# A change to a kernel

A Trainium2 kernel in Tile for eight cores. Each change is traced through the code before it is run; then its result is given, and at the end why.

## The inputs

From the reference program:

~~~python
D_MODEL = 2048
BATCH = 1
SEQ = 256
DEPTH = 2
ROPE_THETA = 10000.0
NORM_EPS = 1e-6
RET_HEADS = 8
RET_DK = D_MODEL // 32
RET_DV = D_MODEL // 16
RET_CHUNK = 128
CONV_WIDTH = D_MODEL // 2
CONV_K = 3
DIFF_HEADS = 8
DIFF_HEAD_DIM = D_MODEL // (2 * DIFF_HEADS)
ATTN_BLOCK = 128
FFN_HIDDEN = -(-8 * D_MODEL // (3 * 256)) * 256
RET_QK = RET_HEADS * RET_DK
RET_V = RET_HEADS * RET_DV
HYB_IN = 2 * RET_QK + 2 * RET_V + 3 * CONV_WIDTH
HYB_CAT = RET_V + CONV_WIDTH
DIFF_QKV = 2 * DIFF_HEADS * 2 * DIFF_HEAD_DIM + DIFF_HEADS * 2 * DIFF_HEAD_DIM
DIFF_CAT = DIFF_HEADS * 2 * DIFF_HEAD_DIM
N_EVEN = (DEPTH + 1) // 2
N_ODD = DEPTH // 2
kernel_name = "hybrid_retention_shortconv_diffattn_swiglu"
_drawn_inputs = setup_float32
def setup_float32(seed: int = 0) -> dict:
    key = jax.random.key(0)
    ks = jax.random.split(key, 18)
    nrm = jax.random.normal
    f32 = jnp.float32
    def gain(k, shape):
        return 1.0 + 0.02 * nrm(k, shape, f32)
    return {
        "x": nrm(ks[0], (BATCH, SEQ, D_MODEL), f32),
        "norm_mix": gain(ks[1], (DEPTH, D_MODEL)),
        "norm_ffn": gain(ks[2], (DEPTH, D_MODEL)),
        "hyb_w_in": nrm(ks[3], (N_EVEN, D_MODEL, HYB_IN), f32) * D_MODEL ** -0.5,
        "hyb_conv_w": nrm(ks[4], (N_EVEN, CONV_K, CONV_WIDTH), f32) * CONV_K ** -0.5,
        "hyb_w_out": nrm(ks[5], (N_EVEN, HYB_CAT, D_MODEL), f32) * HYB_CAT ** -0.5,
        "diff_w_qkv": nrm(ks[6], (N_ODD, D_MODEL, DIFF_QKV), f32) * D_MODEL ** -0.5,
        "diff_q_norm": gain(ks[7], (N_ODD, DIFF_HEAD_DIM)),
        "diff_k_norm": gain(ks[8], (N_ODD, DIFF_HEAD_DIM)),
        "diff_lambda_q1": 0.1 * nrm(ks[9], (N_ODD, DIFF_HEAD_DIM), f32),
        "diff_lambda_k1": 0.1 * nrm(ks[10], (N_ODD, DIFF_HEAD_DIM), f32),
        "diff_lambda_q2": 0.1 * nrm(ks[11], (N_ODD, DIFF_HEAD_DIM), f32),
        "diff_lambda_k2": 0.1 * nrm(ks[12], (N_ODD, DIFF_HEAD_DIM), f32),
        "diff_subln": gain(ks[13], (N_ODD, 2 * DIFF_HEAD_DIM)),
        "diff_w_out": nrm(ks[14], (N_ODD, DIFF_CAT, D_MODEL), f32) * DIFF_CAT ** -0.5,
        "ffn_w_gate": nrm(ks[15], (DEPTH, D_MODEL, FFN_HIDDEN), f32) * D_MODEL ** -0.5,
        "ffn_w_up": nrm(ks[16], (DEPTH, D_MODEL, FFN_HIDDEN), f32) * D_MODEL ** -0.5,
        "ffn_w_down": nrm(ks[17], (DEPTH, FFN_HIDDEN, D_MODEL), f32) * FFN_HIDDEN ** -0.5,
    }
def setup_float32(seed=0):
    import zlib
    import numpy as np
    out = dict(_drawn_inputs(seed))
    spreads = {}
    factors = {'norm_ffn': 3.062,
     'diff_q_norm': 5.393,
     'diff_k_norm': 5.447,
     'diff_lambda_q1': 3.565,
     'diff_subln': 26.984,
     'diff_lambda_q2': 2.738}
    for name, (base, spread) in spreads.items():
        noise = np.random.default_rng([zlib.crc32(name.encode()), seed]).standard_normal(out[name].shape)
        drawn = base * np.exp(spread * noise) if base else spread * noise
        out[name] = __import__('jax').numpy.asarray(drawn.astype(out[name].dtype))
    for name, factor in factors.items():
        out[name] = (out[name] * factor).astype(out[name].dtype)
    return out
def setup_inputs():
    return {k: jnp.asarray(v).astype(jnp.bfloat16) for k, v in setup_float32(0).items()}
~~~

## The kernel

This version passes the check below.

~~~python
import math
import numpy as np
import concourse.bass as bass
from concourse import mybir
BF = mybir.dt.bfloat16
F32 = mybir.dt.float32
H = mybir.dt.float16
AF = mybir.ActivationFunctionType
OP = mybir.AluOpType
ALL = [list(range(8))]
EPS = 1e-6
D = 2048
HID = 704
LAMBDA_INIT = 0.8 - 0.6 * math.exp(-0.3)
def input_shard_spec():
    c8 = ("core_a", "core_b", "hbm")
    return {
        "norm_ffn": (None, c8),
        "hyb_conv_w": (None, None, c8),
        "hyb_w_out": (None, None, c8),
        "diff_w_out": (None, None, c8),
        "ffn_w_gate": (None, None, c8),
        "ffn_w_up": (None, None, c8),
        "ffn_w_down": (None, None, c8),
    }
def _rope(dim):
    inv = 10000.0 ** (-np.arange(0, dim, 2, dtype=np.float32) / dim)
    ang = np.arange(256, dtype=np.float32)[:, None] * inv[None, :]
    return np.cos(ang).T, np.sin(ang).T
def _constants():
    c = {}
    c0, s0 = _rope(64)
    one = np.concatenate([c0, c0], 0)
    ones = np.concatenate([s0, s0], 0)
    k = 64 ** -0.5
    c1, s1 = _rope(128)
    c["tab"] = np.concatenate(
        [
            np.concatenate([one, one * k], 0),
            np.concatenate([ones, ones * k], 0),
        ],
        1,
    )
    c["tab1"] = np.concatenate([np.concatenate([c1, c1], 0), np.concatenate([s1, -s1], 0)], 1)
    rot0 = np.zeros((128, 128), np.float32)
    for b in (0, 64):
        for i in range(32):
            rot0[b + 32 + i, b + i] = -1.0
            rot0[b + i, b + 32 + i] = 1.0
    ident = np.eye(128, dtype=np.float32)
    q = np.arange(128)
    cmask = np.where(q[None, :] <= q[:, None], 0.0, -1e30).astype(np.float32)
    c["mats"] = np.concatenate([ident, rot0, cmask, np.full((128, 128), 1 / 128.0, np.float32),
                                np.full((128, 128), 1 / 256.0, np.float32)], 1)
    dec = np.zeros((8, 128, 256), np.float64)
    for h in range(8):
        lg = math.log(1.0 - 2.0 ** (-5.0 - h))
        dist = (q[None, :] - q[:, None]).astype(np.float64)
        dec[h, :, 0:128] = np.exp(lg * (dist + 128))
        dec[h, :, 128:256] = np.where(dist >= 0, np.exp(lg * np.maximum(dist, 0)), 0.0)
    c["dec"] = dec.astype(np.float32)
    return c
def kernel(tc, ins, outs):
    import ml_dtypes
    nc = tc.nc
    bf = ml_dtypes.bfloat16
    C = _constants()
    tab_d = nc.inline_tensor(C["tab"].astype(np.float32), name="c_tab")
    tab1_d = nc.inline_tensor(C["tab1"].astype(np.float32), name="c_tab1")
    mats_d = nc.inline_tensor(C["mats"].astype(bf), name="c_mats")
    dec_d = nc.inline_tensor(C["dec"].astype(np.float32), name="c_dec")
    idf_d = nc.inline_tensor(np.eye(128, dtype=np.float32), name="c_idf")
    out = outs[0]
    V, S, PE, G = nc.vector, nc.scalar, nc.tensor, nc.gpsimd
    pid = nc.sync.partition_id()
    gpid = nc.gpsimd.partition_id()
    SYNC = mybir.DependencyInfo(mybir.DependencyClass.Sync, mybir.DependencyReason.DATA)
    with (
        tc.sbuf_pool(name="cst", bufs=1) as cst,
        tc.sbuf_pool(name="wgt", bufs=1) as wgt,
        tc.sbuf_pool(name="xch", bufs=1) as xch,
        tc.sbuf_pool(name="wk", bufs=2) as wk,
        tc.psum_pool(name="pa", bufs=6) as pa,
        tc.psum_pool(name="ps", bufs=2) as psm,
    ):
        def acc(name="acc"):
            return pa.tile([128, 512], F32, tag="acc", name=name)
        def sm(name="sm"):
            return psm.tile([128, 512], F32, tag="sm", name=name)
        S.preload_act_table_set("natural_log_exp_and_others")
        epsc = cst.tile([128, 1], F32, name="epsc")
        V.memset(epsc[:], EPS)
        def rsq(o, i, scale=1.0):
            n = i.shape[0]
            S.activation(o, i, AF.Ln, bias=epsc[0:n, :], scale=scale)
            S.activation(o, o, AF.Exp, scale=-0.5)
        def silu(o, t, e):
            S.activation(e, t, AF.Exp, scale=-1.0)
            V.tensor_scalar(e, e, 1.0, None, OP.add)
            V.reciprocal(e, e)
            V.tensor_tensor(o, t, e, OP.mult)
        cat = [xch.tile([128, 8, 2, 128], H, name=f"cat{h}") for h in range(2)]
        xg = [xch.tile([128, 8, 2, 128], H, name=f"xg{h}") for h in range(2)]
        act = [xch.tile([128, 8, 6, 128], H, name=f"act{h}") for h in range(2)]
        act_s = [xch.tile([128, 6, 128], H, name=f"acts{h}") for h in range(2)]
        cat_s = [xch.tile([128, 2, 128], H, name=f"cats{h}") for h in range(2)]
        xg_s = [xch.tile([128, 2, 128], H, name=f"xgs{h}") for h in range(2)]
        st_r = [xch.tile([8, 128], F32, name=f"str{h}") for h in range(2)]
        st_s = [xch.tile([1, 128], F32, name=f"sts{h}") for h in range(2)]
        fin = [cat[h][:].rearrange("p r m t -> p r (m t)").bitcast(BF) for h in range(2)]
        fin_s = [xch.tile([128, 256], BF, name=f"fins{h}") for h in range(2)]
        w_in = wgt.tile([128, 16, 768], BF, name="w_in")
        w_qkv = w_in
        w_o = [wgt.tile([128, 16, 256], BF, name=f"w_o{l}") for l in range(2)]
        w_gu = wgt.tile([128, 16, 2 * HID], BF, name="w_gu")
        w_d = wgt.tile([128, 8, 6, 256], BF, name="w_d")
        hist = []
        def wdma(o, i):
            ins_ = nc.sync.dma_start(out=o, in_=i)
            hist.append(ins_)
            if len(hist) > 3:
                tc.add_manual_dep(ins_.ins, hist[-4].ins.name, SYNC, reason="dma window")
            return ins_
        def load_gu(l):
            up = ins["ffn_w_up"][l].rearrange("(k p) f -> p k f", p=128)
            wdma(w_gu[:, :, 704:768], up[:, :, 640:704])
            for k in range(0, 16, 2):
                wdma(w_gu[:, k:k + 2, 0:704],
                     ins["ffn_w_gate"][l, k * 128:(k + 2) * 128, :].rearrange("(k p) f -> p k f", p=128))
                wdma(w_gu[:, k:k + 2, 768:1408], up[:, k:k + 2, 0:640])
        def load_d(l):
            for r in range(8):
                b = r * HID
                wdma(w_d[:, r, 0:5, :], ins["ffn_w_down"][l, b:b + 640, :].rearrange("(j p) c -> p j c", p=128))
            wdma(w_d[0:64, :, 5, :],
                 ins["ffn_w_down"][l].rearrange("(r h) c -> h r c", r=8)[640:704, :, :])
        def load_o(l):
            for k in range(0, 16, 8):
                wdma(w_o[l][:, k:k + 8, :],
                     ins["hyb_w_out" if l == 0 else "diff_w_out"][0, k * 128:(k + 8) * 128, :].rearrange("(k p) f -> p k f", p=128))
        flat = [act[h][:].rearrange("p r j t -> p (r j t)") for h in range(2)]
        xn = [flat[h][:, 0:D].bitcast(BF) for h in range(2)]
        xs = [flat[h][:, D:2 * D] for h in range(2)]
        wdma(xn[0], ins["x"][0, 0:128, :])
        vecs = cst.tile([33, 128], BF, name="vecs")
        mats = cst.tile([128, 5, 128], BF, name="mats")
        tab = cst.tile([128, 2, 256], F32, name="tab")
        tab1 = cst.tile([128, 2, 256], F32, name="tab1")
        dec = cst.tile([128, 256], F32, name="dec")
        idf = cst.tile([128, 128], F32, name="idf")
        G.dma_start(out=mats[:], in_=mats_d[:, :].rearrange("p (a f) -> p a f", a=5))
        G.dma_start(out=vecs[0:16, :], in_=ins["norm_mix"][0].rearrange("(k p) -> k p", p=128))
        for i, (a, b) in enumerate(((0, 16), (1, 20))):
            G.dma_start(out=vecs[b:b + 2, :], in_=ins["norm_ffn"][a].rearrange("(k p) -> k p", p=128))
        G.dma_start(out=vecs[18:20, :], in_=ins["norm_mix"][1, bass.ds(gpid * 256, 256)].rearrange("(k p) -> k p", p=128))
        G.dma_start(out=vecs[22:25, :], in_=ins["hyb_conv_w"][0])
        G.dma_start(out=vecs[25:26, :], in_=ins["diff_q_norm"][:, :])
        G.dma_start(out=vecs[26:27, :], in_=ins["diff_k_norm"][:, :])
        G.dma_start(out=vecs[27:29, :], in_=ins["diff_subln"][0].rearrange("(k p) -> k p", p=128))
        for i, nm in enumerate(("diff_lambda_q1", "diff_lambda_k1", "diff_lambda_q2", "diff_lambda_k2")):
            G.dma_start(out=vecs[29 + i:30 + i, :], in_=ins[nm][:, :])
        G.dma_start(out=tab[:], in_=tab_d[:, :].rearrange("p (a f) -> p a f", a=2))
        G.dma_start(out=tab1[:], in_=tab1_d[:, :].rearrange("p (a f) -> p a f", a=2))
        G.dma_start(out=dec[:], in_=dec_d[bass.ds(gpid, 1), :, :].rearrange("a p f -> p (a f)"))
        G.dma_start(out=idf[:], in_=idf_d[:, :])
        xown = wk.tile([128, 2, 256], BF, name="xown", bufs=1)
        G.dma_start(out=xown[:], in_=ins["x"][0, :, bass.ds(gpid * 256, 256)].rearrange("(h p) c -> p h c", p=128))
        wi = ins["hyb_w_in"][0]
        wq = ins["diff_w_qkv"][0]
        def win(base, n, dst):
            kk = 16 if n == 64 else 8
            for k in range(0, 16, kk):
                wdma(w_in[:, k:k + kk, dst:dst + n],
                     wi[k * 128:(k + kk) * 128, bass.ds(pid * n + base, n)].rearrange("(k p) f -> p k f", p=128))
        win(0, 64, 0)
        win(512, 64, 64)
        win(1024, 128, 128)
        wdma(xn[1], ins["x"][0, 128:256, :])
        win(4096, 128, 256)
        win(5120, 128, 384)
        win(2048, 128, 512)
        win(3072, 128, 640)
        load_o(0)
        load_gu(0)
        load_d(0)
        idh = cst.tile([128, 128], H, name="idh")
        V.tensor_copy(idh[:], mats[:, 0, :])
        ident, ROT0, cmask, on128, on256 = (mats[:, i, :] for i in range(5))
        C0, S0 = (tab[:, i, :] for i in range(2))
        C1, S1 = (tab1[:, i, :] for i in range(2))
        on8 = cst.tile([8, 128], F32, name="on8")
        V.memset(on8[:], 1.0 / D)
        oncol = cst.tile([128, 1], BF, name="oncol")
        V.memset(oncol[:], 1.0)
        onf = cst.tile([128, 128], F32, name="onf")
        V.memset(onf[:], 1.0)
        uT = cst.tile([128, 258], F32, name="uT")
        V.memset(uT[:, 0:2], 0.0)
        for h in range(2):
            V.memset(act_s[h][64:128, 5, :], 0.0)
        vp = psm.tile([128, 1024], BF, tag="sm", name="vp")
        PE.transpose(vp[:, 0:33], vecs[0:33, :], ident[0:33, 0:33])
        vec = cst.tile([128, 33], F32, name="vec")
        V.tensor_copy(vec[:], vp[:, 0:33])
        g_mix0 = vec[:, 0:16]
        lprod = cst.tile([128, 2], F32, name="lprod")
        V.tensor_tensor(lprod[:, 0:1], vec[:, 29:30], vec[:, 30:31], OP.mult)
        V.tensor_tensor(lprod[:, 1:2], vec[:, 31:32], vec[:, 32:33], OP.mult)
        lps = sm("lps")
        PE.matmul(lps[:, 0:2], lhsT=onf[:], rhs=lprod[:], start=True, stop=True)
        lexp = cst.tile([128, 2], F32, name="lexp")
        S.activation(lexp[:], lps[:, 0:2], AF.Exp)
        nlam = cst.tile([128, 1], F32, name="nlam")
        V.tensor_tensor(nlam[:], lexp[:, 1:2], lexp[:, 0:1], OP.subtract)
        V.tensor_scalar(nlam[:], nlam[:], -LAMBDA_INIT, None, OP.add)
        subg = cst.tile([128, 2], F32, name="subg")
        V.tensor_scalar(subg[:], vec[:, 27:29], 1.0 - LAMBDA_INIT, None, OP.mult)
        xres = [cst.tile([128, 2, 128], F32, name=f"xres{h}") for h in range(2)]
        for h in range(2):
            xp = psm.tile([128, 1024], BF, tag="sm", name="xp")
            for m in range(2):
                PE.transpose(xp[:, m * 128:(m + 1) * 128], xown[:, h, m * 128:(m + 1) * 128], ident)
            V.tensor_copy(xres[h][:], xp[:, 0:256].rearrange("p (m t) -> p m t", m=2))
        with tc.collective(
            replica_groups=ALL, sems=30,
            shared_outs=[t[:] for t in (*cat, *xg, *act, *st_r)],
        ) as cc:
            sems = list(cc.sems)
            def bcast(dst, src, pat):
                sem = sems.pop()
                inc = cc.remote_dma_broadcast_einops(dst, src, remote_sem=sem, repeat=pat)
                cc.wait_inc(sem, inc, acquire=[dst])
            def prep(h):
                sq = flat[h][:, 2 * D:3 * D].bitcast(BF)
                ss = wk.tile([128, 1], F32, tag="t8", bufs=12, name="ssx")
                S.activation(sq, xn[h], AF.Square, accum_out=ss[:])
                rs = wk.tile([128, 1], F32, tag="t8", bufs=12, name="rsx")
                rsq(rs[:], ss[:], 1.0 / D)
                V.tensor_scalar(xs[h], xn[h], rs[:], None, OP.mult)
                for c in range(2):
                    tp = psm.tile([128, 8, 128], H, tag="sm", name="tp")
                    for j in range(8):
                        k = c * 8 + j
                        PE.transpose(tp[:, j, :], xs[h][:, k * 128:(k + 1) * 128], idh[:])
                    V.tensor_tensor(
                        xg[h][:, c * 4:(c + 1) * 4, :, :].rearrange("p r m t -> p (r m) t"), tp[:],
                        g_mix0[:, c * 8:(c + 1) * 8].unsqueeze(2).to_broadcast([128, 8, 128]), OP.mult)
            def kt(buf, k):
                return buf[:, k // 2, k % 2, :]
            kr0 = cst.tile([64, 256], H, name="kr0")
            v0 = [cst.tile([128, 128], H, name=f"v0_{h}") for h in range(2)]
            def stage_a0(h):
                t0 = h * 128
                p_qk = acc("p_qk")
                for k in range(16):
                    PE.matmul(p_qk[:, 0:128], lhsT=w_in[:, k, 0:128], rhs=kt(xg[h], k), start=k == 0, stop=k == 15)
                p_v = acc("p_v")
                for k in range(16):
                    PE.matmul(p_v[:, 0:128], lhsT=kt(xg[h], k), rhs=w_in[:, k, 128:256], start=k == 0, stop=k == 15)
                qk = wk.tile([128, 128], H, tag="t256", bufs=8, name="qk")
                S.copy(qk[:], p_qk[:, 0:128])
                S.copy(v0[h][:], p_v[:, 0:128])
                p_r = sm("p_r")
                PE.matmul(p_r[:, 0:128], lhsT=ROT0, rhs=qk[:], start=True, stop=True)
                t1 = wk.tile([128, 128], F32, tag="t512", bufs=10, name="t1")
                V.tensor_tensor(t1[:], qk[:], C0[:, t0:t0 + 128], OP.mult)
                t2 = wk.tile([128, 128], F32, tag="t512", bufs=10, name="t2")
                V.tensor_tensor(t2[:], p_r[:, 0:128], S0[:, t0:t0 + 128], OP.mult)
                qr = wk.tile([64, 128], H, tag="t256", bufs=8, name="qr")
                V.tensor_tensor(qr[:], t1[0:64, :], t2[0:64, :], OP.add)
                V.tensor_tensor(kr0[:, t0:t0 + 128], t1[64:128, :], t2[64:128, :], OP.add)
                nb = h + 1
                p_s = sm("p_s")
                for j in range(nb):
                    PE.matmul(p_s[:, j * 128:(j + 1) * 128], lhsT=kr0[:, j * 128:(j + 1) * 128], rhs=qr[:], start=True, stop=True)
                inn = wk.tile([128, 256], H, tag="t512", bufs=10, name="inn")
                V.tensor_tensor(inn[:, 0:nb * 128], p_s[:, 0:nb * 128], dec[:, 256 - nb * 128:256], OP.mult)
                p_cx = acc("p_cx")
                for i in range(2):
                    for k in range(16):
                        PE.matmul(p_cx[:, i * 128:(i + 1) * 128], lhsT=w_in[:, k, 256 + i * 128:384 + i * 128], rhs=kt(xg[h], k),
                                  start=k == 0, stop=k == 15)
                p_o = sm("p_o")
                for j in range(nb):
                    PE.matmul(p_o[:, 0:128], lhsT=v0[j][:], rhs=inn[:, j * 128:(j + 1) * 128], start=j == 0, stop=j == nb - 1)
                sq = wk.tile([128, 128], BF, tag="t256", bufs=8, name="sqo")
                S.activation(sq[:], p_o[:, 0:128], AF.Square)
                o_sb = wk.tile([128, 128], F32, tag="t512", bufs=10, name="o_sb")
                V.tensor_copy(o_sb[:], p_o[:, 0:128])
                p_ss = sm("p_ss")
                PE.matmul(p_ss[:, 0:128], lhsT=on128, rhs=sq[:], start=True, stop=True)
                rr = wk.tile([128, 128], F32, tag="t512", bufs=10, name="rr0")
                rsq(rr[:], p_ss[:, 0:128])
                V.tensor_tensor(o_sb[:], o_sb[:], rr[:], OP.mult)
                ccs = wk.tile([128, 128], F32, tag="t512", bufs=10, name="ccs")
                S.copy(ccs[:], p_cx[:, 0:128])
                V.tensor_tensor(uT[:, 2 + t0:130 + t0], ccs[:], p_cx[:, 128:256], OP.mult)
                y = wk.tile([128, 128], F32, tag="t512", bufs=10, name="y")
                V.tensor_scalar(y[:], uT[:, t0:t0 + 128], vec[:, 22:23], None, OP.mult)
                V.scalar_tensor_tensor(y[:], uT[:, 1 + t0:129 + t0], vec[:, 23:24], y[:], OP.mult, OP.add)
                V.scalar_tensor_tensor(y[:], uT[:, 2 + t0:130 + t0], vec[:, 24:25], y[:], OP.mult, OP.add)
                p_g = acc("p_g")
                for i in range(2):
                    for k in range(16):
                        PE.matmul(p_g[:, i * 128:(i + 1) * 128], lhsT=w_in[:, k, 512 + i * 128:640 + i * 128], rhs=kt(xg[h], k),
                                  start=k == 0, stop=k == 15)
                sg = wk.tile([128, 128], F32, tag="t512", bufs=10, name="sg")
                eg = wk.tile([128, 128], F32, tag="t512", bufs=10, name="eg")
                silu(sg[:], p_g[:, 0:128], eg[:])
                V.tensor_tensor(cat_s[h][:, 1, :], y[:], p_g[:, 128:256], OP.mult)
                V.tensor_tensor(cat_s[h][:, 0, :], o_sb[:], sg[:], OP.mult)
                bcast(cat[h][:], cat_s[h][:], "R p k f -> S p R k f")
            def norm_send(h, psum, gc):
                V.tensor_tensor(xres[h][:], xres[h][:], psum, OP.add)
                sq = wk.tile([128, 2, 128], BF, tag="t512", bufs=10, name="sqn")
                S.activation(sq[:], xres[h][:], AF.Square)
                for m in range(2):
                    V.tensor_scalar(xg_s[h][:, m, :], xres[h][:, m, :], vec[:, gc + m:gc + m + 1], None, OP.mult)
                bcast(xg[h][:], xg_s[h][:], "R p k f -> S p R k f")
                p_st = sm("p_st")
                for m in range(2):
                    PE.matmul(p_st[0:1, 0:128], lhsT=oncol[:], rhs=sq[:, m, :], start=m == 0, stop=m == 1)
                S.copy(st_s[h][:], p_st[0:1, 0:128])
                bcast(st_r[h][:], st_s[h][:], "R p f -> S (R p) f")
            def rstd(h):
                p_b = sm("p_b")
                PE.matmul(p_b[:, 0:128], lhsT=on8[:], rhs=st_r[h][:], start=True, stop=True)
                r = wk.tile([128, 128], F32, tag="t512", bufs=10, name="rstd")
                rsq(r[:], p_b[:, 0:128])
                return r
            def stage_b(l, h):
                p = acc("p_b")
                for m in range(2):
                    n = 0
                    for r in range(8):
                        for kk in range(2):
                            wkt = (r + 8 * kk) if l == 0 else (2 * r + kk)
                            PE.matmul(p[:, m * 128:(m + 1) * 128], lhsT=w_o[l][:, wkt, m * 128:(m + 1) * 128],
                                      rhs=cat[h][:, r, kk, :], start=n == 0, stop=n == 15)
                            n += 1
                norm_send(h, p[:, 0:256].rearrange("p (m t) -> p m t", m=2), 16 if l == 0 else 20)
            def stage_c(l, h):
                pg, pu, px = acc("pg"), acc("pu"), acc("px")
                slots = [(pg, i, i * 128) for i in range(4)] + [(pu, i, 768 + i * 128) for i in range(4)]
                slots += [(px, 0, 512), (px, 1, 640), (px, 2, 1280)]
                for k in range(16):
                    for p, i, w in slots:
                        PE.matmul(p[:, i * 128:(i + 1) * 128], lhsT=w_gu[:, k, w:w + 128], rhs=kt(xg[h], k),
                                  start=k == 0 and i == 0, stop=k == 15, skip_group_check=True)
                r = rstd(h)
                rb = r[:].unsqueeze(1).to_broadcast([128, 4, 128])
                v4 = lambda p: p[:].rearrange("p (a f) -> p a f", a=4)
                tg = wk.tile([128, 4, 128], F32, tag="t2k", bufs=7, name="tg")
                V.tensor_tensor(tg[:], v4(pg), rb, OP.mult)
                sg = wk.tile([128, 4, 128], F32, tag="t2k", bufs=7, name="sgc")
                eg = wk.tile([128, 4, 128], F32, tag="t2k", bufs=7, name="egc")
                silu(sg[:], tg[:], eg[:])
                tu = wk.tile([128, 4, 128], F32, tag="t2k", bufs=7, name="tu")
                V.tensor_tensor(tu[:], v4(pu), rb, OP.mult)
                V.tensor_tensor(act_s[h][:, 0:4, :], sg[:], tu[:], OP.mult)
                bcast(act[h][:, :, 0:4, :], act_s[h][:, 0:4, :], "R p k f -> S p R k f")
                tx = wk.tile([128, 3, 128], F32, tag="t2k", bufs=7, name="tx")
                V.tensor_tensor(tx[:], px[:, 0:384].rearrange("p (a f) -> p a f", a=3), rb[:, 0:3, :], OP.mult)
                sx = wk.tile([128, 2, 128], F32, tag="t1k", bufs=6, name="sx")
                ex = wk.tile([128, 2, 128], F32, tag="t1k", bufs=6, name="ex")
                silu(sx[:], tx[:, 0:2, :], ex[:])
                V.tensor_tensor(act_s[h][:, 4, :], sx[:, 0, :], tx[:, 2, :], OP.mult)
                V.tensor_tensor(act_s[h][0:64, 5, :], sx[0:64, 1, :], tx[64:128, 1, :], OP.mult)
                bcast(act[h][:, :, 4:6, :], act_s[h][:, 4:6, :], "R p k f -> S p R k f")
            dk = [(r, j) for r in range(8) for j in range(4)] + [(r, j) for r in range(8) for j in (4, 5)]
            def stage_d0(h):
                p = acc("p_d")
                for n, (r, j) in enumerate(dk):
                    kp = 64 if j == 5 else 128
                    for m in range(2):
                        PE.matmul(p[:, m * 128:(m + 1) * 128], lhsT=w_d[0:kp, r, j, m * 128:(m + 1) * 128],
                                  rhs=act[h][0:kp, r, j, :], start=n == 0 and m == 0, stop=n == 47, skip_group_check=True)
                norm_send(h, p[:, 0:256].rearrange("p (m t) -> p m t", m=2), 18)
            def stage_d1(h):
                p = acc("p_d1")
                for m in range(2):
                    PE.matmul(p[:, m * 128:(m + 1) * 128], lhsT=xres[h][:, m, :], rhs=idf[:], start=m == 0, stop=False, skip_group_check=True)
                for n, (r, j) in enumerate(dk):
                    kp = 64 if j == 5 else 128
                    PE.matmul(p[:, 0:256], lhsT=act[h][0:kp, r, j, :], rhs=w_d[0:kp, r, j, :],
                              start=False, stop=n == 47, skip_group_check=True)
                V.tensor_copy(fin_s[h][:], p[:, 0:256])
                bcast(fin[h], fin_s[h][:], "R p f -> S p R f")
                nc.sync.dma_start(out=out[0, h * 128:(h + 1) * 128, :].rearrange("p (r c) -> p r c", r=8), in_=fin[h])
            kr1 = cst.tile([128, 2, 256], F32, name="kr1")
            v1 = [cst.tile([128, 256], H, name=f"v1_{h}") for h in range(2)]
            scale = 128 ** -0.5
            def stage_a1(h):
                t0 = h * 128
                p_qk, p_v = acc("p_qk1"), acc("p_v1")
                for k in range(16):
                    for i in range(4):
                        PE.matmul(p_qk[:, i * 128:(i + 1) * 128], lhsT=w_qkv[:, k, i * 128:(i + 1) * 128], rhs=kt(xg[h], k),
                                  start=k == 0 and i == 0, stop=k == 15, skip_group_check=True)
                r = rstd(h)
                q4 = p_qk[:].rearrange("p (a f) -> p a f", a=4)
                rb = r[:].unsqueeze(1).to_broadcast([128, 4, 128])
                t = wk.tile([128, 4, 128], F32, tag="t2k", bufs=7, name="tqk")
                V.tensor_tensor(t[:], q4, rb, OP.mult)
                sq = wk.tile([128, 4, 128], BF, tag="t1k", bufs=6, name="sqk")
                S.activation(sq[:], t[:], AF.Square)
                qg = wk.tile([128, 4, 128], F32, tag="t2k", bufs=7, name="qg")
                V.tensor_scalar(qg[:, 0:2, :], t[:, 0:2, :], vec[:, 25:26], None, OP.mult)
                V.tensor_scalar(qg[:, 2:4, :], t[:, 2:4, :], vec[:, 26:27], None, OP.mult)
                for k in range(16):
                    PE.matmul(p_v[:, 0:256], lhsT=kt(xg[h], k), rhs=w_qkv[:, k, 512:768], start=k == 0, stop=k == 15)
                p_rc = sm("p_rc")
                PE.matmul(p_rc[:, 0:1], lhsT=st_r[h][:], rhs=on8[:, 0:1], start=True, stop=True)
                rc = wk.tile([128, 1], F32, tag="t8", bufs=12, name="rc")
                rsq(rc[:], p_rc[:, 0:1])
                S.activation(v1[h][:], p_v[:, 0:256], AF.Copy, scale=rc[:])
                p_ss = sm("p_ss1")
                PE.matmul(p_ss[:], lhsT=on128, rhs=sq[:].rearrange("p a f -> p (a f)"), start=True, stop=True)
                rr = wk.tile([128, 4, 128], F32, tag="t2k", bufs=7, name="rr1")
                rsq(rr[:], p_ss[:].rearrange("p (a f) -> p a f", a=4))
                cb = C1[:, t0:t0 + 128].unsqueeze(1).to_broadcast([128, 4, 128])
                sb = S1[:, t0:t0 + 128].unsqueeze(1).to_broadcast([128, 4, 128])
                u1 = wk.tile([128, 4, 128], F32, tag="t2k", bufs=7, name="u1")
                V.tensor_tensor(u1[:], qg[:], cb, OP.mult)
                u2 = wk.tile([128, 4, 128], F32, tag="t2k", bufs=7, name="u2")
                V.tensor_tensor(u2[0:64], qg[64:128], sb[64:128], OP.mult)
                V.tensor_tensor(u2[64:128], qg[0:64], sb[0:64], OP.mult)
                V.tensor_tensor(u1[:], u1[:], u2[:], OP.add)
                qr = wk.tile([128, 2, 128], F32, tag="t1k", bufs=6, name="qr1")
                V.tensor_tensor(qr[:], u1[:, 0:2, :], rr[:, 0:2, :], OP.mult)
                V.tensor_tensor(kr1[:, :, t0:t0 + 128], u1[:, 2:4, :], rr[:, 2:4, :], OP.mult)
                nk = (h + 1) * 128
                p_s = acc("p_s1")
                for m in range(2):
                    PE.matmul(p_s[:, m * 256:m * 256 + nk], lhsT=qr[:, m, :], rhs=kr1[:, m, 0:nk], start=m == 0, stop=False, skip_group_check=True)
                for m in range(2):
                    PE.matmul(p_s[:, m * 256 + t0:m * 256 + t0 + 128], lhsT=ident, rhs=cmask, start=False, stop=m == 1, skip_group_check=True)
                ps3 = p_s[:].rearrange("p (m k) -> p m k", m=2)
                mx = wk.tile([128, 2], F32, tag="t8", bufs=12, name="mx")
                V.tensor_reduce(mx[:], ps3[:, :, 0:nk], mybir.AxisListType.X, OP.max)
                nm = wk.tile([128, 2], F32, tag="t8", bufs=12, name="nm")
                V.tensor_scalar(nm[:], mx[:], -scale, None, OP.mult)
                pr = wk.tile([128, 2, 256], F32, tag="t2k", bufs=7, name="pr")
                sums = wk.tile([128, 2], F32, tag="t8", bufs=12, name="sums")
                for m in range(2):
                    S.activation(pr[:, m, 0:nk], ps3[:, m, 0:nk], AF.Exp, bias=nm[:, m:m + 1], scale=scale, accum_out=sums[:, m:m + 1])
                ri = wk.tile([128, 2], F32, tag="t8", bufs=12, name="ri")
                V.reciprocal(ri[:], sums[:])
                V.tensor_tensor(ri[:, 1:2], ri[:, 1:2], nlam[:], OP.mult)
                V.tensor_scalar(pr[:, 1, 0:nk], pr[:, 1, 0:nk], ri[:, 1:2], None, OP.mult)
                w = wk.tile([128, 256], H, tag="t512", bufs=10, name="wat")
                V.scalar_tensor_tensor(w[:, 0:nk], pr[:, 0, 0:nk], ri[:, 0:1], pr[:, 1, 0:nk], OP.mult, OP.add)
                p_t = psm.tile([128, 8, 128], H, tag="sm", name="p_t")
                for j in range(h + 1):
                    PE.transpose(p_t[:, j, :], w[:, j * 128:(j + 1) * 128], idh[:])
                wT = wk.tile([128, 2, 128], H, tag="t512", bufs=10, name="wT")
                S.copy(wT[:, 0:h + 1, :], p_t[:, 0:h + 1, :])
                p_o = sm("p_o1")
                for e in range(2):
                    for j in range(h + 1):
                        PE.matmul(p_o[:, e * 128:(e + 1) * 128], lhsT=v1[j][:, e * 128:(e + 1) * 128], rhs=wT[:, j, :],
                                  start=j == 0, stop=j == h)
                o3 = p_o[:, 0:256].rearrange("p (e f) -> p e f", e=2)
                sqo = wk.tile([128, 2, 128], BF, tag="t512", bufs=10, name="sqo1")
                S.activation(sqo[:], o3, AF.Square)
                p_so = sm("p_so")
                for e in range(2):
                    PE.matmul(p_so[:, 0:128], lhsT=on256, rhs=sqo[:, e, :], start=e == 0, stop=e == 1)
                ro = wk.tile([128, 128], F32, tag="t512", bufs=10, name="ro")
                rsq(ro[:], p_so[:, 0:128])
                for e in range(2):
                    V.scalar_tensor_tensor(cat_s[h][:, e, :], o3[:, e, :], subg[:, e:e + 1], ro[:], OP.mult, OP.mult)
                bcast(cat[h][:], cat_s[h][:], "R p k f -> S p R k f")
            for h in range(2):
                prep(h)
                stage_a0(h)
            for i in range(3):
                for k in range(0, 16, 8):
                    wdma(w_qkv[:, k:k + 8, i * 256:(i + 1) * 256],
                         wq[k * 128:(k + 8) * 128, bass.ds(pid * 256 + 2048 * i, 256)].rearrange("(k p) f -> p k f", p=128))
            load_o(1)
            for h in range(2):
                stage_b(0, h)
            for h in range(2):
                stage_c(0, h)
            load_gu(1)
            for h in range(2):
                stage_d0(h)
            load_d(1)
            for h in range(2):
                stage_a1(h)
            for h in range(2):
                stage_b(1, h)
            for h in range(2):
                stage_c(1, h)
            for h in range(2):
                stage_d1(h)
~~~

## The check

Each version is built for the chip and then run in the instruction-level simulator with its race detector on. The run must end, and the outputs must be finite and agree with the reference within bounds. A version can fail by a data race, a semaphore race, a deadlock, NaN or inf, wrong values, a read of memory that it has not written, or a refusal by the build. The simulator fills memory that was never written with NaN and refuses most reads of bytes that still belong to an earlier tile. Tile gives a tile its slot at its first write; tiles of one tag take their slots in the order in which the code first writes them, while other ready work may be reordered; a deadlock over slots is found when the kernel is built.

## Change 1, to the kernel above

~~~diff
--- before.py
+++ after.py
@@ -21,7 +21,7 @@
         "diff_w_out": (None, None, c8),
         "ffn_w_gate": (None, None, c8),
         "ffn_w_up": (None, None, c8),
-        "ffn_w_down": (None, None, c8),
+        "ffn_w_down": (None, c8, None),
     }
 def _rope(dim):
     inv = 10000.0 ** (-np.arange(0, dim, 2, dtype=np.float32) / dim)
@@ -96,16 +96,18 @@
             S.activation(o, o, AF.Exp, scale=-0.5)
         def silu(o, t, e):
             S.activation(e, t, AF.Exp, scale=-1.0)
-            V.tensor_scalar(e, e, 1.0, None, OP.add)
-            V.reciprocal(e, e)
-            V.tensor_tensor(o, t, e, OP.mult)
+            V.tensor_scalar(e, e, 1e18, 1.0, OP.min, OP.add)
+            S.activation(e, e, AF.Ln)
+            S.activation(e, e, AF.Exp, scale=-1.0)
+            V.scalar_tensor_tensor(o, t, -100.0, e, OP.max, OP.mult)
         cat = [xch.tile([128, 8, 2, 128], H, name=f"cat{h}") for h in range(2)]
         xg = [xch.tile([128, 8, 2, 128], H, name=f"xg{h}") for h in range(2)]
-        act = [xch.tile([128, 8, 6, 128], H, name=f"act{h}") for h in range(2)]
+        rs_r = [[xch.tile([128, 8, 128], H, name=f"rsr{h}{m}") for m in range(2)] for h in range(2)]
+        rs_s = [[xch.tile([128, 8, 128], H, name=f"rss{h}{m}") for m in range(2)] for h in range(2)]
         act_s = [xch.tile([128, 6, 128], H, name=f"acts{h}") for h in range(2)]
         cat_s = [xch.tile([128, 2, 128], H, name=f"cats{h}") for h in range(2)]
         xg_s = [xch.tile([128, 2, 128], H, name=f"xgs{h}") for h in range(2)]
-        st_r = [xch.tile([8, 128], F32, name=f"str{h}") for h in range(2)]
+        st_r = [xch.tile([128, 128], F32, name=f"str{h}") for h in range(2)]
         st_s = [xch.tile([1, 128], F32, name=f"sts{h}") for h in range(2)]
         fin = [cat[h][:].rearrange("p r m t -> p r (m t)").bitcast(BF) for h in range(2)]
         fin_s = [xch.tile([128, 256], BF, name=f"fins{h}") for h in range(2)]
@@ -113,7 +115,7 @@
         w_qkv = w_in
         w_o = [wgt.tile([128, 16, 256], BF, name=f"w_o{l}") for l in range(2)]
         w_gu = wgt.tile([128, 16, 2 * HID], BF, name="w_gu")
-        w_d = wgt.tile([128, 8, 6, 256], BF, name="w_d")
+        w_d = wgt.tile([128, 6, D], BF, name="w_d")
         hist = []
         def wdma(o, i):
             ins_ = nc.sync.dma_start(out=o, in_=i)
@@ -129,18 +131,17 @@
                      ins["ffn_w_gate"][l, k * 128:(k + 2) * 128, :].rearrange("(k p) f -> p k f", p=128))
                 wdma(w_gu[:, k:k + 2, 768:1408], up[:, k:k + 2, 0:640])
         def load_d(l):
-            for r in range(8):
-                b = r * HID
-                wdma(w_d[:, r, 0:5, :], ins["ffn_w_down"][l, b:b + 640, :].rearrange("(j p) c -> p j c", p=128))
-            wdma(w_d[0:64, :, 5, :],
-                 ins["ffn_w_down"][l].rearrange("(r h) c -> h r c", r=8)[640:704, :, :])
+            for j in range(5):
+                wdma(w_d[:, j, :], ins["ffn_w_down"][l, j * 128:(j + 1) * 128, :])
+            wdma(w_d[0:64, 5, :], ins["ffn_w_down"][l, 640:704, :])
         def load_o(l):
             for k in range(0, 16, 8):
                 wdma(w_o[l][:, k:k + 8, :],
                      ins["hyb_w_out" if l == 0 else "diff_w_out"][0, k * 128:(k + 8) * 128, :].rearrange("(k p) f -> p k f", p=128))
-        flat = [act[h][:].rearrange("p r j t -> p (r j t)") for h in range(2)]
-        xn = [flat[h][:, 0:D].bitcast(BF) for h in range(2)]
-        xs = [flat[h][:, D:2 * D] for h in range(2)]
+        xst = [xch.tile([128, D], BF, name=f"xst{h}") for h in range(2)]
+        xn = [xst[h][:] for h in range(2)]
+        scr = w_gu[:].rearrange("p k f -> p (k f)")
+        xs = [scr[:, 14336 + h * D:14336 + (h + 1) * D].bitcast(H) for h in range(2)]
         wdma(xn[0], ins["x"][0, 0:128, :])
         vecs = cst.tile([33, 128], BF, name="vecs")
         mats = cst.tile([128, 5, 128], BF, name="mats")
@@ -148,8 +149,8 @@
         tab1 = cst.tile([128, 2, 256], F32, name="tab1")
         dec = cst.tile([128, 256], F32, name="dec")
         idf = cst.tile([128, 128], F32, name="idf")
-        G.dma_start(out=mats[:], in_=mats_d[:, :].rearrange("p (a f) -> p a f", a=5))
-        G.dma_start(out=vecs[0:16, :], in_=ins["norm_mix"][0].rearrange("(k p) -> k p", p=128))
+        S.dma_start(out=mats[:], in_=mats_d[:, :].rearrange("p (a f) -> p a f", a=5))
+        S.dma_start(out=vecs[0:16, :], in_=ins["norm_mix"][0].rearrange("(k p) -> k p", p=128))
         for i, (a, b) in enumerate(((0, 16), (1, 20))):
             G.dma_start(out=vecs[b:b + 2, :], in_=ins["norm_ffn"][a].rearrange("(k p) -> k p", p=128))
         G.dma_start(out=vecs[18:20, :], in_=ins["norm_mix"][1, bass.ds(gpid * 256, 256)].rearrange("(k p) -> k p", p=128))
@@ -159,12 +160,9 @@
         G.dma_start(out=vecs[27:29, :], in_=ins["diff_subln"][0].rearrange("(k p) -> k p", p=128))
         for i, nm in enumerate(("diff_lambda_q1", "diff_lambda_k1", "diff_lambda_q2", "diff_lambda_k2")):
             G.dma_start(out=vecs[29 + i:30 + i, :], in_=ins[nm][:, :])
-        G.dma_start(out=tab[:], in_=tab_d[:, :].rearrange("p (a f) -> p a f", a=2))
-        G.dma_start(out=tab1[:], in_=tab1_d[:, :].rearrange("p (a f) -> p a f", a=2))
+        S.dma_start(out=tab[:], in_=tab_d[:, :].rearrange("p (a f) -> p a f", a=2))
         G.dma_start(out=dec[:], in_=dec_d[bass.ds(gpid, 1), :, :].rearrange("a p f -> p (a f)"))
-        G.dma_start(out=idf[:], in_=idf_d[:, :])
         xown = wk.tile([128, 2, 256], BF, name="xown", bufs=1)
-        G.dma_start(out=xown[:], in_=ins["x"][0, :, bass.ds(gpid * 256, 256)].rearrange("(h p) c -> p h c", p=128))
         wi = ins["hyb_w_in"][0]
         wq = ins["diff_w_qkv"][0]
         def win(base, n, dst):
@@ -174,35 +172,45 @@
                      wi[k * 128:(k + kk) * 128, bass.ds(pid * n + base, n)].rearrange("(k p) f -> p k f", p=128))
         win(0, 64, 0)
         win(512, 64, 64)
+        wdma(xn[1], ins["x"][0, 128:256, :])
         win(1024, 128, 128)
-        wdma(xn[1], ins["x"][0, 128:256, :])
         win(4096, 128, 256)
         win(5120, 128, 384)
         win(2048, 128, 512)
         win(3072, 128, 640)
+        wdma(xown[:], ins["x"][0, :, bass.ds(pid * 256, 256)].rearrange("(h p) c -> p h c", p=128))
         load_o(0)
         load_gu(0)
         load_d(0)
+        wdma(tab1[:], tab1_d[:, :].rearrange("p (a f) -> p a f", a=2))
+        wdma(idf[:], idf_d[:, :])
         idh = cst.tile([128, 128], H, name="idh")
         V.tensor_copy(idh[:], mats[:, 0, :])
         ident, ROT0, cmask, on128, on256 = (mats[:, i, :] for i in range(5))
         C0, S0 = (tab[:, i, :] for i in range(2))
         C1, S1 = (tab1[:, i, :] for i in range(2))
-        on8 = cst.tile([8, 128], F32, name="on8")
+        on8 = cst.tile([128, 128], F32, name="on8")
         V.memset(on8[:], 1.0 / D)
-        oncol = cst.tile([128, 1], BF, name="oncol")
-        V.memset(oncol[:], 1.0)
+        onb = cst.tile([128, 128], BF, name="onb")
+        V.memset(onb[:], 1.0)
+        V.memset(w_d[64:128, 5, :], 0.0)
+        for h in range(2):
+            V.memset(st_r[h][:], 0.0)
         onf = cst.tile([128, 128], F32, name="onf")
         V.memset(onf[:], 1.0)
         uT = cst.tile([128, 258], F32, name="uT")
         V.memset(uT[:, 0:2], 0.0)
         for h in range(2):
             V.memset(act_s[h][64:128, 5, :], 0.0)
+        vec = cst.tile([128, 33], F32, name="vec")
+        gmx = cst.tile([128, 16], F32, name="gmx")
+        vp0 = psm.tile([128, 1024], BF, tag="sm", name="vp0")
+        PE.transpose(vp0[:, 0:16], vecs[0:16, :], ident[0:16, 0:16])
+        V.tensor_copy(gmx[:], vp0[:, 0:16])
+        g_mix0 = gmx[:]
         vp = psm.tile([128, 1024], BF, tag="sm", name="vp")
         PE.transpose(vp[:, 0:33], vecs[0:33, :], ident[0:33, 0:33])
-        vec = cst.tile([128, 33], F32, name="vec")
         V.tensor_copy(vec[:], vp[:, 0:33])
-        g_mix0 = vec[:, 0:16]
         lprod = cst.tile([128, 2], F32, name="lprod")
         V.tensor_tensor(lprod[:, 0:1], vec[:, 29:30], vec[:, 30:31], OP.mult)
         V.tensor_tensor(lprod[:, 1:2], vec[:, 31:32], vec[:, 32:33], OP.mult)
@@ -223,15 +231,15 @@
             V.tensor_copy(xres[h][:], xp[:, 0:256].rearrange("p (m t) -> p m t", m=2))
         with tc.collective(
             replica_groups=ALL, sems=30,
-            shared_outs=[t[:] for t in (*cat, *xg, *act, *st_r)],
+            shared_outs=[t[:] for t in (*cat, *xg, *rs_r[0], *rs_r[1], *st_r)],
         ) as cc:
             sems = list(cc.sems)
             def bcast(dst, src, pat):
                 sem = sems.pop()
-                inc = cc.remote_dma_broadcast_einops(dst, src, remote_sem=sem, repeat=pat)
+                inc = cc.remote_dma_broadcast_einops(dst, src, remote_sem=sem, **{"rearrange" if pat.startswith("R P S") else "repeat": pat})
                 cc.wait_inc(sem, inc, acquire=[dst])
             def prep(h):
-                sq = flat[h][:, 2 * D:3 * D].bitcast(BF)
+                sq = scr[:, 14336 + (2 + h) * D:14336 + (3 + h) * D]
                 ss = wk.tile([128, 1], F32, tag="t8", bufs=12, name="ssx")
                 S.activation(sq, xn[h], AF.Square, accum_out=ss[:])
                 rs = wk.tile([128, 1], F32, tag="t8", bufs=12, name="rsx")
@@ -319,9 +327,9 @@
                 bcast(xg[h][:], xg_s[h][:], "R p k f -> S p R k f")
                 p_st = sm("p_st")
                 for m in range(2):
-                    PE.matmul(p_st[0:1, 0:128], lhsT=oncol[:], rhs=sq[:, m, :], start=m == 0, stop=m == 1)
+                    PE.matmul(p_st[:, 0:128], lhsT=onb[:], rhs=sq[:, m, :], start=m == 0, stop=m == 1)
                 S.copy(st_s[h][:], p_st[0:1, 0:128])
-                bcast(st_r[h][:], st_s[h][:], "R p f -> S (R p) f")
+                bcast(st_r[h][0:8, :], st_s[h][:], "R p f -> S (R p) f")
             def rstd(h):
                 p_b = sm("p_b")
                 PE.matmul(p_b[:, 0:128], lhsT=on8[:], rhs=st_r[h][:], start=True, stop=True)
@@ -358,7 +366,6 @@
                 tu = wk.tile([128, 4, 128], F32, tag="t2k", bufs=7, name="tu")
                 V.tensor_tensor(tu[:], v4(pu), rb, OP.mult)
                 V.tensor_tensor(act_s[h][:, 0:4, :], sg[:], tu[:], OP.mult)
-                bcast(act[h][:, :, 0:4, :], act_s[h][:, 0:4, :], "R p k f -> S p R k f")
                 tx = wk.tile([128, 3, 128], F32, tag="t2k", bufs=7, name="tx")
                 V.tensor_tensor(tx[:], px[:, 0:384].rearrange("p (a f) -> p a f", a=3), rb[:, 0:3, :], OP.mult)
                 sx = wk.tile([128, 2, 128], F32, tag="t1k", bufs=6, name="sx")
@@ -366,24 +373,35 @@
                 silu(sx[:], tx[:, 0:2, :], ex[:])
                 V.tensor_tensor(act_s[h][:, 4, :], sx[:, 0, :], tx[:, 2, :], OP.mult)
                 V.tensor_tensor(act_s[h][0:64, 5, :], sx[0:64, 1, :], tx[64:128, 1, :], OP.mult)
-                bcast(act[h][:, :, 4:6, :], act_s[h][:, 4:6, :], "R p k f -> S p R k f")
-            dk = [(r, j) for r in range(8) for j in range(4)] + [(r, j) for r in range(8) for j in (4, 5)]
+            def stage_d(h):
+                for m in range(2):
+                    for c in range(2):
+                        p = acc("p_d")
+                        for i in range(4):
+                            r = c * 4 + i
+                            for j in range(6):
+                                PE.matmul(p[:, i * 128:(i + 1) * 128], lhsT=w_d[:, j, (2 * r + m) * 128:(2 * r + m + 1) * 128],
+                                          rhs=act_s[h][:, j, :], start=j == 0, stop=j == 5)
+                        o = rs_s[h][m][:, c * 4:(c + 1) * 4, :].rearrange("p r f -> p (r f)")
+                        if c == 0:
+                            S.copy(o, p[:])
+                        else:
+                            V.tensor_copy(o, p[:])
+                    bcast(rs_r[h][m][:], rs_s[h][m][:], "R P S F -> S P R F")
             def stage_d0(h):
-                p = acc("p_d")
-                for n, (r, j) in enumerate(dk):
-                    kp = 64 if j == 5 else 128
-                    for m in range(2):
-                        PE.matmul(p[:, m * 128:(m + 1) * 128], lhsT=w_d[0:kp, r, j, m * 128:(m + 1) * 128],
-                                  rhs=act[h][0:kp, r, j, :], start=n == 0 and m == 0, stop=n == 47, skip_group_check=True)
+                stage_d(h)
+                p = acc("p_rs")
+                for m in range(2):
+                    for r in range(8):
+                        PE.matmul(p[:, m * 128:(m + 1) * 128], lhsT=idh[:], rhs=rs_r[h][m][:, r, :], start=r == 0, stop=r == 7)
                 norm_send(h, p[:, 0:256].rearrange("p (m t) -> p m t", m=2), 18)
             def stage_d1(h):
+                stage_d(h)
                 p = acc("p_d1")
                 for m in range(2):
-                    PE.matmul(p[:, m * 128:(m + 1) * 128], lhsT=xres[h][:, m, :], rhs=idf[:], start=m == 0, stop=False, skip_group_check=True)
-                for n, (r, j) in enumerate(dk):
-                    kp = 64 if j == 5 else 128
-                    PE.matmul(p[:, 0:256], lhsT=act[h][0:kp, r, j, :], rhs=w_d[0:kp, r, j, :],
-                              start=False, stop=n == 47, skip_group_check=True)
+                    PE.matmul(p[:, m * 128:(m + 1) * 128], lhsT=xres[h][:, m, :], rhs=idf[:], start=True, stop=False)
+                    for r in range(8):
+                        PE.matmul(p[:, m * 128:(m + 1) * 128], lhsT=rs_r[h][m][:, r, :], rhs=idh[:], start=False, stop=r == 7)
                 V.tensor_copy(fin_s[h][:], p[:, 0:256])
                 bcast(fin[h], fin_s[h][:], "R p f -> S p R f")
                 nc.sync.dma_start(out=out[0, h * 128:(h + 1) * 128, :].rearrange("p (r c) -> p r c", r=8), in_=fin[h])
~~~

### Trace

1. Inventory, in diff order.
   - `ffn_w_down` is sharded on rows, 704 per core.
   - `silu` becomes min/add, Ln, Exp(-1), then max/mult.
   - `act` goes; `rs_r` and `rs_s` (4 tiles each, 2048 B) come; `st_r` has 128 rows.
   - `w_d` is [128, 6, 2048]; `load_d` makes six loads.
   - `xn` moves to `xst`; `xs` and `sq` move into `scr`, a flat view of `w_gu`.
   - Several constant loads change queue; `xn[1]`, `xown`, `tab1`, `idf` are reordered.
   - `on8` is [128,128], `onb` replaces `oncol`; memsets of `w_d[64:128,5]` and `st_r`; `gmx` and `vp0` (tag "sm").
   - `shared_outs` and `bcast` (a `rearrange` form) change; `norm_send` uses `onb` and `st_r[h][0:8]`.
   - `stage_c` loses both broadcasts; `stage_d` computes partial products locally and exchanges them; `stage_d0` and `stage_d1` sum eight pieces.

2. Row sharding. A core holds hidden rows 0..703 of its share. `load_d` puts rows j*128 in `w_d[:, j, :]` for j=0..4 and rows 640..703 in `w_d[0:64, 5, :]`. `stage_c` fills `act_s` slots 0..3 with hidden 0..511, slot 4 with 512..639, slot 5 rows 0:64 with 640..703. The indices agree. Rows 64:128 of slot 5 are set by `V.memset(w_d[64:128, 5, :], 0.0)` and `V.memset(act_s[h][64:128, 5, :], 0.0)`; neither load touches them, so 0 times 0 is added.

3. `silu` operands. `V.scalar_tensor_tensor(o, t, -100.0, e, OP.max, OP.mult)` has at most one PSUM input (`p_g`), with `e` in SBUF. With t=0: e=1, then 2, ln 0.693, exp(-) 0.5, result 0. For t=-200, Exp gives inf in fp32, min makes it 1e18, and the product is about -1e-16. Correct for ordinary t; Exp itself does reach inf for t below about -88.

4. Space. Out: 2 x 12288 = 24576 B of `act`. In: 8192 + 8192 + 2 x 4096 = 24576 B. `w_d` stays 24576 B. `onb` and `gmx` add about 300 B, so growth is small.

5. `scr` bounds. `w_gu` has 16*1408 = 22528 elements per partition. `xs[0]` is 14336..16383, `xs[1]` 16384..18431, `sq` for h=0 18432..20479, for h=1 20480..22527. It fits exactly, covering k=10 from column 256 through k=15 complete.

6. Who owns those bytes at that time? In code order `load_gu(0)` stands before the collective; at k=10,12,14 it writes `w_gu[:, k:k + 2, 0:704]` and `w_gu[:, k:k + 2, 768:1408]`, and it also writes columns 704:768. Only afterwards does `prep(h)` issue `S.activation(sq, xn[h], AF.Square, ...)` and `V.tensor_scalar(xs[h], xn[h], rs[:], ...)` into the same bytes. Dependencies follow the traced order, so the write-after-write makes prep wait for the loads and then overwrite them. No race arises.

7. Is the weight reloaded before use? The calls after prep are the `w_qkv` loads, `load_o(1)`, `stage_b(0, h)`, `stage_c(0, h)`, then `load_gu(1)`. Nothing refills `w_gu` between prep and `stage_c(0, 0)`. Its loop reads `lhsT=w_gu[:, k, w:w + 128]`: k=0..9 are weights, k=10 is weights below column 256, k=11..15 are scratch. The old scratch lay in `act`, which was not yet live. This fault is certain on every schedule.

8. Size of the damage. The `sq` part holds x squared, mean near 1 where a weight has spread 2048^-0.5 = 0.022. The `xs` part is fp16 bits read as bf16: 3.0 is 0x4200, which reads as 32; 4.0 is 0x4400, which reads as 512. All are finite. About 250 to 380 rows of `sq` per column, against `xg` values scaled by the 3.062 of `norm_ffn`, give gate and up values with spread of roughly 80 to 100; a column with an `xs` entry above 4 (about 30 of 524288) adds values near 1500.

9. Consequence. Gates below -88 are common, so `S.activation(e, t, AF.Exp, scale=-1.0)` makes inf, which the min hides. Next, `V.tensor_tensor(act_s[h][:, 0:4, :], sg[:], tu[:], OP.mult)` writes fp16, whose limit is 65504. Ordinary products are near 1e4, tails and the 1500 columns times 100 give 1.5e5. So fp16 overflow is expected; inf enters the `w_d` matmul with weights of both signs, giving inf and NaN in `rs_s`, in `xres`, and in the RMS statistics. Whether the cast saturates the Trainium skill does not say; then the failure would be finite wrong values.

10. `st_r`. Rows 8:128 are zeroed before the collective, rows 0:8 come remotely, and `on8` is 1/2048 in every row, so the sum is unchanged. `p_rc` contracts over 128 rows likewise. Closed by `V.memset(st_r[h][:], 0.0)`. Entry handshake of the collective is not printed.

11. Semaphores. Per h: a0 1, b 2, d0 2+2, a1 1, b 2, d1 2+1, which is 13; 26 of 30.

12. PSUM groups in `stage_d`: each i runs j=0..5 with its own start. As the PSUM rules of the Trainium skill state, a start clears bits across the bank, not data; earlier slices are already complete, so they stand. `stage_d1` runs m=0 to the end before m=1 starts; same closure.

13. Reuse of `rs_r[h]` in layer 1: a peer's second send needs `xg[h]` and `cat[h]` from every core, and each core sends these only after `p_rs` has read `rs_r[h]`. Causally ordered.

14. Weighing. The overwrite of `w_gu` by `prep` is certain and reaches `stage_c(0, 0)` first. The magnitudes forecast overflow, inf then NaN, rather than merely wrong finite numbers; finite wrong values are the second candidate.

Verdict before the run: it produces NaN or inf (chance of passing: 4 in 100).

### Result

The version produced NaN or inf.

~~~text
concourse.bass_interp.WorkerFailure: Worker process crashed during simulation: 1 (exit code 1), 2 (exit code 1), 4 (exit code 1), 5 (exit code 1), 6 (exit code 1), 8 (exit code 1)
Worker 1 raised bass_rust.NonfiniteError: dt.float32@tg_898_set:[[512, 128], [1, 512]]_acted has 21835 nonfinite elements, 33.31756591796875%
(The other workers' errors are in this exception's `raised`, and on stderr.)
~~~

## Trying a fix

Steps 6 and 7 found it. `tg` comes from `pg` in `stage_c`, over the overwritten `w_gu`; `_acted` likely marks `Exp` of -`tg`, overflowing in 21835 of 65536 elements on worker 1. The other workers' errors are not printed. `load_gu(0)` must follow both `prep` calls.

~~~diff
--- before.py
+++ after.py
@@ -181,5 +181,4 @@
         wdma(xown[:], ins["x"][0, :, bass.ds(pid * 256, 256)].rearrange("(h p) c -> p h c", p=128))
         load_o(0)
-        load_gu(0)
         load_d(0)
         wdma(tab1[:], tab1_d[:, :].rearrange("p (a f) -> p a f", a=2))
@@ -493,4 +492,5 @@
                 prep(h)
                 stage_a0(h)
+            load_gu(0)
             for i in range(3):
                 for k in range(0, 16, 8):
~~~

The gate and up loads now wait for the last reads of `xs` and `sq`, and refill all of `w_gu` before `stage_c(0, 0)`. Gates return to a spread near 3, far from -88. No tile, byte or semaphore is added, and the DMA window still points only backwards, so no cycle arises. What remains is a second fault hidden in the row-sharded exchange of `stage_d`, its fp16 partial sums or the final sums; steps 10 to 13 favour them. Chance of passing: 85 in 100.

The patched version passed the check.

The run confirms that reloading `w_gu` after `prep` cures the fault; the patched version was not run on a chip. The forecast's "last reads of `xs` and `sq`" is wrong: `sq` is written and never read. "`load_gu(0)` must follow" is too strong, since scratch outside `w_gu` would also do. Given up is the overlap of this load with `prep` that the kernel before change 1 allowed; directly after the second `prep` was another place.

## Why change 1 failed

The deciding rule comes from the code: a later write to the same bytes replaces the weights, and Tile keeps the two writes in code order. Before change 1 the scratch lay in `act`, which was not yet live, so `load_gu(0)` could stand early.

On a chip the same ordered overwrite gives wrong values, so harm is not limited to the checker; the inf itself would be clipped by the `OP.min`.

The trace in hindsight. The forecast was right, by the real cause; steps 6 and 7 decided it, and the patched version passed with nothing but `load_gu(0)` moved. Step 8 is false in "spread of roughly 80 to 100": it counted `xs` entries only "above 4". Entries between 3 and 4 (about 0.26 %, 0.7 to 1 per column of 256 to 384 rows) read as 32 to 512 and dominate; a normal spread of 80 to 100 would put 13 to 19 % below -88.7, while 33.3 % implies about 206. Step 9 sought the failure downstream, "inf, which the min hides", then fp16 overflow; the nonfinite result of `Exp` on `tg` was already refused. The fp16 cast doubt stays open, since the failing run stopped earlier. Step 7's list of the calls after `prep` leaves out `stage_a0`, which does not touch `w_gu`, so its conclusion stands. The other counts hold: 24576 B, 26 semaphores.

To carry over. When scratch moves into a weight buffer, check whether that buffer's load is written before or after the scratch in code order, and whether a reload comes before the first use.
